# A change to a kernel

A Trainium2 kernel in raw Bass. Each change is traced through the code before it is run; then its result is given, and at the end why.

## The inputs

From the reference program:

~~~python
D_MODEL = 1024
BATCH = 1
SEQ = 512
DEPTH = 2
GRID_W = 64
CTX_LEN = 256
N_MIXERS = 2
N_ATTN_LAYERS = (DEPTH + N_MIXERS - 1) // N_MIXERS
N_RET_LAYERS = DEPTH // N_MIXERS
HEAD_DIM = 64
N_HEADS = D_MODEL // HEAD_DIM
N_KV_HEADS = N_HEADS // 4
GQA_GROUP = N_HEADS // N_KV_HEADS
WINDOW = 128
ATTN_BLOCK = 128
ATTN_PROJ = (N_HEADS + 2 * N_KV_HEADS) * HEAD_DIM
RET_HEADS = D_MODEL // 256
RET_QK_DIM = D_MODEL // RET_HEADS
RET_V_DIM = 2 * D_MODEL // RET_HEADS
RET_VWIDTH = 2 * D_MODEL
RET_CHUNK = 128
RET_PROJ = 2 * D_MODEL + 2 * RET_VWIDTH
D_FF = -(-8 * D_MODEL // (3 * 256)) * 256
ROPE_BASE = 10000.0
EPS = 1e-6
NEG_INF = -1e30
N_GROUPS = 4
GROUP_W = D_MODEL // N_GROUPS
HEADS = 4
HEAD_DIM_2 = GROUP_W // HEADS
CHUNK = 128
DIFF_QK = HEAD_DIM_2 // 2
ROT_HALF = DIFF_QK // 2
ROPE_THETA = 10000.0
Q_BLOCK = 128
D_FF_2 = 2816
G_AU, G_AV, G_BX, G_BB, G_BC, G_CF, G_DQ, G_DK, G_DV = range(9)
IN_COLS = 9 * GROUP_W
KV_COL0 = G_DK * GROUP_W
def setup_inputs(seed=0):
    out = dict(first_inputs(seed))
    for name, value in second_inputs(seed + 1).items():
        if name != "x":
            out[name + "_2"] = value
    return out
def setup_inputs(seed=0):
    import zlib
    import numpy as np
    out = dict(_drawn_inputs(seed))
    spreads = {}
    factors = {'norm1_g': 6.986,
     'norm2_g': 5.839,
     'attn_q_norm': 8.0,
     'attn_k_norm': 8.0,
     'attn_sink': 8.0,
     'ret_gn_g': 8.0,
     'norm1_g_2': 5.331,
     'norm2_g_2': 26.606,
     'gmlp_bs_2': 64.0,
     'lambda_q1_2': 41.89,
     'lambda_k1_2': 5.937,
     'lambda_q2_2': 119.643,
     'lambda_k2_2': 8.0,
     'subln_g_2': 200.0,
     'final_g_2': 23.787,
     'gmlp_ws_2': 2.704}
    for name, (base, spread) in spreads.items():
        noise = np.random.default_rng([zlib.crc32(name.encode()), seed]).standard_normal(out[name].shape)
        drawn = base * np.exp(spread * noise) if base else spread * noise
        out[name] = jnp.asarray(drawn.astype(out[name].dtype))
    for name, factor in factors.items():
        out[name] = (out[name] * factor).astype(out[name].dtype)
    return out
~~~

## The kernel

This version passes the check below. Parts that the changes do not touch are left out, as marked.

~~~python
from contextlib import ExitStack
import concourse.bass as bass
from concourse import mybir
import numpy as np
ALU = mybir.AluOpType
ACT = mybir.ActivationFunctionType
F32 = mybir.dt.float32
F32R = mybir.dt.float32r
BF16 = mybir.dt.bfloat16
AX = mybir.AxisListType.X
P = 128
D = 1024
KT = D // P
S = 512
L = 256
T = S + L
# ... lines 17 to 40 left out
    def up(self, name, event, by=1):
        h = self.handle(name)
        self.n[name] += by
        self.values[name, event] = self.n[name]
        return h, by
# ... lines 46 to 48 left out
def plan_units():
    units, first = [], {}
    def add(key, tensor, indices, n):
# ... lines 52 to 67 left out
class Memory:
# ... lines 69 to 72 left out
        self.HH = t("HH", [P, KT, T], F32R)
        self.HL = t("HL", [P, KT, T], F32R)
# ... lines 75 to 84 left out
        self.ONE = t("ONE", [P, P])
# ... lines 86 to 89 left out
        self.PS = [ctx.enter_context(nc.psum_tensor(f"PS{b}", [P, 1024], F32)) for b in range(4)]
# ... lines 91 to 113 left out
    def feed_forward(self):
# ... lines 115 to 121 left out
        self.top = top
        self.TT = [t(f"TT{i}", [P, T]) for i in range(5)]
        self.RS = t("RS", [P, T])
# ... lines 125 to 134 stand in the diff
        self.aSQ = t("aSQ", [P, T])
        self.aRI = t("aRI", [P, T])
        self.aT2 = t("aT2", [P, S])
        self.aKF = t("aKF", [P, T])
        self.aCOS = t("aCOS", [P, S])
        self.aSIN = t("aSIN", [P, S])
        self.aBD = t("aBD", [P, P])
# ... lines 142 to 153 stand in the diff
        t = self.tile
        self.rQ = t("rQ", [P, 2, S])
        self.rK = t("rK", [P, 2, T])
# ... lines 157 to 201 left out
def bank(ps, m):
    return ps[m // 2][:, 512 * (m % 2):512 * (m % 2) + 512]
def flat(t, a, b):
# ... lines 205 to 210 stand in the diff
        PE.wait_ge(*on("w_lo", u))
        if after:
            PE.wait_ge(*on(*after))
        hi, lo = src
        for k in range(nk):
            if ready:
                PE.wait_ge(*on(ready[0], (*ready[1:], k)))
            for i, (w, h) in enumerate(((WH, hi), (WH, lo), (WL, hi))):
                for a, b, _ in segs:
                    mm = PE.matmul(dst[:, a:b], w[u % 2][:, k * P:(k + 1) * P], h[:, k, a:b],
                                   start=(k == 0 and i == 0), stop=(k == nk - 1 and i == 2))
        mm.then_inc(*on.up("product", u))
    def product_rows(u, nk, k0, width, tiles, dst, first, last, ready=None):
# ... lines 224 to 232 left out
    def ada_sum(l, nb, buf, before):
        for half in range(2):
            PE.wait_ge(*on(f"ada_load{half}", (l, nb)))
# ... lines 236 to 240 left out
            mm.then_inc(*on.up("ada_sum", (l, nb, half)))
    def ada_turn(l, nb, ev):
        PE.wait_ge(*on("ada_copied", (l, nb)))
# ... lines 244 to 246 left out
        mm.then_inc(*on.up("ada_turned", (l, nb)))
    def before_part(l, nb):
        return (l, nb - 1) if nb else (l - 1, NA - 1) if l else None
    def mean_square(tag, segs, summed):
        if summed:
            PE.wait_ge(*on("squared", (tag, KT - 1)))
            PE.wait_ge(*on("square_summed", (tag, KT - 2)))
            for i, t in enumerate((M.WK[2], M.WK[1])):
                for a, b, _ in segs:
                    mm = PE.matmul(PS[2][:, a:b], M.ONE[:, :], t[:, a:b], start=(i == 0), stop=(i == 1))
            mm.then_inc(*on.up("mean_square", tag))
            return
        for k in range(KT):
            PE.wait_ge(*on("squared", (tag, k)))
            for a, b, _ in segs:
                mm = PE.matmul(PS[2][:, a:b], M.ONE[:, :], M.WK[k % 2][:, a:b], start=(k == 0), stop=(k == KT - 1))
            if k < KT - 1:
                mm.then_inc(*on.up("square_taken", (tag, k)))
        mm.then_inc(*on.up("mean_square", tag))
# ... lines 266 to 272 stand in the diff
    def feed_forward(l, ada):
        segs = segments(l)
        gate = "gate_taken" if l < 2 else "gate_taken_conv"
# ... lines 276 to 296 left out
    def attention():
        u = FIRST["qkv"]
        buf = (flat(M.aV, 0, 8).rearrange("p (a n) -> p a n", a=4), M.aAR)
        for n in range(10):
            half = n % 2
# ... lines 302 to 310 left out
            if n < 8:
                ada_turn(0, A0 + n, M.aKF)
        PE.wait_ge(*on("rms", ("q", 9)))
        for half in range(2):
# ... lines 315 to 374 stand in the diff
        for h in range(4):
            u = FIRST["ret"] + 16 * h
            after = ("r_out", (h - 1, 3)) if h else None
            product(u, PS[0], (HH, HL), KT, IMG, after, ("h_lo", "1a") if h == 0 else None)
            product(u + 1, PS[1], (HH, HL), KT, IMG)
            product(u + 2, PS[2], (HH, HL), KT, ALL)
            product(u + 3, PS[3], (HH, HL), KT, ALL)
            for e in range(2):
                product(u + 4 + e, PS[e][:, 512:1024], (HH, HL), KT, IMG)
# ... lines 384 to 417 left out
            for n in range(4):
                half = n % 2
# ... lines 420 to 431 left out
    def mixers(l):
# ... lines 433 to 485 left out
        for b in range(3 if n > S else 2):
            nm, k0 = (6, 0) if b < 2 else (2, S)
            qs, m0, w = (M.dQS, 0, T) if b < 2 else (M.Z[:, 10:12, S:T], 4, L)
# ... lines 489 to 531 left out
    for nb in range(A0):
# ... lines 533 to 550 left out
def scalar_program(AC, M, on, FIRST, UNITS):
    PS, X, HH, MOD = M.PS, M.X, M.HH, M.MOD
    COPY, SQUARE, IDENT, EXP = ACT.Copy, ACT.Square, ACT.Identity, ACT.Exp
    def refill(u):
# ... lines 555 to 560 left out
        AC.activation(M.WH[u % 2][:, 0:n], M.WR[u % 2][:, 0:n], COPY).then_inc(*on.up("w_hi", u))
    def ada_copy(l, nb, ev):
        AC.wait_ge(*on("ada_sum", (l, nb, 1)))
        if nb:
            AC.wait_ge(*on("ada_turned", (l, nb - 1)))
        AC.activation(ev, M.acc, COPY).then_inc(*on.up("ada_copied", (l, nb)))
    def rsqrt(tag, dst, var, tmp, ready):
        AC.wait_ge(*on(*ready))
        AC.activation(dst, var, ACT.Abs_reciprocal_sqrt, bias=M.EPSC[:, 0:1]).then_inc(*on.up("rsqrt", tag))
        AC.wait_ge(*on("rsqrt", tag))
        AC.activation(tmp, dst, SQUARE, scale=0.5 ** 0.5).then_inc(*on.up("rsqrt_half", tag))
# ... lines 572 to 578 left out
    def norm(tag, l, which, segs):
        n = segs[-1][1]
        rsqrt(tag, M.RI[:, 0:n], PS[2][:, 0:n], M.RS[:, 0:n], ("mean_square", tag))
        for k in range(KT):
            if k in (3, 6):
                AC.wait_ge(*on("h_pool", (tag, k)))
                AC.activation(HH[:, k, 0:n], M.TT[3 + (k == 6)][:, 0:n], COPY).then_inc(*on.up("h_hi", (tag, k)))
# ... lines 586 to 599 left out
    def feed_forward(l, ada, tag):
        n = segments(l)[-1][1]
        SG, HF = M.WK[0], M.WK[1]
        for ch in range(CH):
            up, down = FIRST["up", l, ch], FIRST["down", l, ch]
            for j in range(FC):
# ... lines 606 to 615 left out
                else:
                    AC.activation(SG[:, 0:n], PS[0][:, 0:n], COPY, scale=M.CW[:, l - 2, jj, 1:2]).then_inc(*on.up("conv_mid", (l, jj)))
# ... lines 618 to 621 left out
                AC.activation(M.DH[:, j, 0:n], HF[:, 0:n], COPY).then_inc(*on.up("d_hi", (l, jj)))
            for m in range(KT):
                refill(down + m + 2)
                if ch == CH - 1 and tag:
                    AC.wait_ge(*on("x_down", (l, ch, m)))
                    if m > 1:
                        AC.wait_ge(*on("square_summed", (tag, m - 2)))
# ... lines 629 to 635 stand in the diff
            if n:
                AC.wait_ge(*on("rope", n - 1))
            AC.activation(raw[:, :], PS[half][:, 0:T], COPY).then_inc(*on.up("q_raw", n))
            AC.activation(M.aSQ[:, :], PS[half][:, 0:T], SQUARE).then_inc(*on.up("q_squared", n))
            refill(u + n + 2)
            if n < 8:
                ada_copy(0, A0 + n, M.aKF[:, 0:512])
# ... lines 643 to 646 left out
            if n == 9:
                AC.wait_ge(*on("k_lo", (0, 1, 1)))
            dst = M.aQ[:, n, S:T] if n < 8 else M.aKF[:, 0:L]
            AC.activation(dst, raw[:, S:T], COPY).then_inc(*on.up("rope_ctx", n))
            if n < 8:
                continue
            AC.wait_ge(*on("rope", n))
            AC.wait_ge(*on("rope_ctx", n))
# ... lines 655 to 706 stand in the diff
            u = FIRST["ret"] + 16 * h
            for i in range(4):
                refill(u + 2 + i)
            AC.wait_ge(*on("product", u + 3))
            for a in range(2):
                AC.activation(M.rK[:, a, S:T], PS[2 + a][:, S:T], COPY).then_inc(*on.up("rK_ctx", (h, a)))
# ... lines 713 to 716 left out
            for n in range(4):
                refill(u + 8 + n)
                if n == 0:
                    lf, lb = M.LG[:, h:h + 1], M.LG[:, h + 4:h + 5]
                    AC.wait_ge(*on("r_dist", (h, 1)))
                    AC.activation(M.rDC[:, :], M.rDC[:, :], EXP, scale=lf).then_inc(*on.up("r_decay_exp", (h, 0)))
                    AC.activation(M.rTMP, M.rTMP, EXP, scale=lb).then_inc(*on.up("r_decay_exp", (h, 1)))
            AC.wait_ge(*on("product", u + 9))
            for m in (0, 2, 4):
                AC.activation(M.rV[:, m, :], vb[m], COPY).then_inc(*on.up("rV", (h, m)))
            for e in range(4):
                d = PS[2 - e // 2][:, 512 * (e % 2):512 * (e % 2) + 512]
                AC.wait_ge(*on("r_values", (h, e)))
                AC.activation(M.rO[:, e, :], d, COPY).then_inc(*on.up("r_copied", (h, e)))
# ... lines 731 to 740 left out
            for e in range(4):
                AC.wait_ge(*on("y", (h, e)))
                AC.activation(M.rYH[:, e, :], M.rO[:, e, :], COPY).then_inc(*on.up("y_hi", (h, e)))
            for n in range(4):
                refill(u + 14 + n)
    def mixers(l):
# ... lines 747 to 753 left out
        for m in range(nt):
            AC.activation(M.AV[:, m, :], bank(PS, m)[:, 0:L], ACT.Gelu_apprx_tanh).then_inc(*on.up("av_gelu", (l, m)))
        AC.wait_ge(*on("lambda_dots", l))
        AC.activation(M.LAM[:, 0:2], M.LAM[:, 0:2], EXP).then_inc(*on.up("lambda_exp", l))
        for i in range(12):
            refill(u + 4 + i)
            AC.wait_ge(*on("product", u + 2 + i))
            AC.activation(Z[:, i, 0:n], PS[i % 2][:, 0:n], COPY).then_inc(*on.up("z_copied", (l, i)))
        refill(u + 16)
        AC.wait_ge(*on("product", u + 14))
        AC.activation(M.DK[:, 0, :], PS[0][:, 0:T], COPY).then_inc(*on.up("z_copied", (l, 12)))
# ... lines 765 to 767 left out
        for q, t in enumerate((T1, T2)):
            mm = nt // 2
            AC.activation(t[:, 0:mm * L], flat(M.AV, q * mm, (q + 1) * mm), SQUARE).then_inc(*on.up("av_squared", (l, q)))
# ... lines 771 to 773 left out
        AC.activation(M.DK[:, 1, :], PS[1][:, 0:T], COPY).then_inc(*on.up("z_copied", (l, 13)))
        for v in range(2):
            refill(u + 18 + v)
            AC.wait_ge(*on("conv_product", (l, v)))
            AC.activation(T2[:, 0:n], T1[:, 0:n], COPY, scale=M.SW[:, v, 1:2]).then_inc(*on.up("sconv_mid", (l, v)))
        AC.wait_ge(*on("product", u + 17))
        for m in range(6):
            AC.activation(M.DV[:, m, :], bank(PS, m)[:, 0:L], COPY).then_inc(*on.up("dv_copied", (l, m)))
        def features(ms):
            for i, m in enumerate(ms):
                AC.wait_ge(*on("dft_features", (l, m)))
                AC.activation(M.Y[:, i, :, :], PS[i % 2][:, :].rearrange("p (t d) -> p t d", t=2)[:, :, 0:2 * P],
                              COPY).then_inc(*on.up("dft_copied", (l, m)))
        features(range(4))
        AC.wait_ge(*on("sconv", (l, 1)))
        for t, zt in ((0, 0), (1, 1), (2, 4), (3, 5)):
            AC.activation(HH[:, t, 0:n], Z[:, zt, 0:n], COPY).then_inc(*on.up("mix_hi", (l, t)))
# ... lines 791 to 798 left out
        for b in range(3 if n > S else 2):
            nm = 6 if b < 2 else 2
            w = nm * P
            for step in range(8 + 3):
                i = step
                if i < 8:
                    for mp in range(2):
# ... lines 806 to 810 left out
                        AC.activation(M.dP[mp][i % (3 - mp)][:, 0:w], PS[mp][:, 0:w], EXP, bias=M.dNM[:, i, mp:mp + 1],
                                      scale=32 ** -0.5, accum_out=M.dRL[:, i, mp:mp + 1]).then_inc(*on.up("d_exp", (l, b, i, mp)))
# ... lines 813 to 839 left out
    AC.activation(M.LT[0], M.LT[1], EXP, scale=-1.0).then_inc(*on.up("decay_exp", 0))
    for nb in range(A0):
# ... lines 842 to 872 left out
def vector_program(VE, M, on, FIRST, UNITS):
    PS, X, HH, HL, MOD, SCL = M.PS, M.X, M.HH, M.HL, M.MOD, M.SCL
# ... lines 875 to 881 left out
    def step(ins, event):
        ins.then_inc(*on.up("step", event))
        VE.wait_ge(*on("step", event))
# ... lines 885 to 896 left out
    def newton(tag, dst, var, tmp):
        VE.wait_ge(*on("rsqrt_half", tag))
        step(VE.scalar_tensor_tensor(tmp, var, EPS, tmp, ALU.add, ALU.mult), ("newton", tag))
        VE.scalar_tensor_tensor(dst, tmp, 1.5, dst, ALU.subtract, ALU.mult, reverse0=True).then_inc(*on.up("rms", tag))
# ... lines 901 to 934 left out
    def feed_forward(l, ada):
# ... lines 936 to 938 left out
        for ch in range(CH):
            up, down = FIRST["up", l, ch], FIRST["down", l, ch]
            for j in range(FC):
# ... lines 942 to 959 left out
                VE.tensor_tensor(M.DL[:, j, 0:n], HF[:, 0:n], M.DH[:, j, 0:n].bitcast(F32),
                                 ALU.subtract).then_inc(*on.up("d_lo", (l, ch, j)))
            for m in range(KT):
                refill(down + m + 2)
                VE.wait_ge(*on("product", down + m))
                for a, b, j in segs:
                    i = VE.scalar_tensor_tensor(X[:, m, a:b], PS[m % 2][:, a:b], MOD[:, l, 40 + m, j:j + 1], X[:, m, a:b],
                                                ALU.mult, ALU.add)
                i.then_inc(*on.up("x_down", (l, ch, m)))
        if ada is not None:
            ada_finish(ada, 2, 0, NV)
# ... lines 971 to 978 stand in the diff
            refill(u + n + 2)
            newton(("q", n), M.aRI[:, :], PS[2][:, 0:T], M.aSQ[:, :])
# ... lines 981 to 988 left out
            if n == 9:
                VE.wait_ge(*on("k_hi2", (0, 1, 1)))
            dst = M.aQ[:, n, 0:S] if n < 8 else M.aKF[:, L:T]
# ... lines 992 to 1061 stand in the diff
        VE.wait_ge(*on("table", "retention"))
        VE.memset(M.rON[:, :], 1.0 / 512).then_inc(*on.up("step", "rON"))
        def rope(h, what, pa, pb, dst):
# ... lines 1065 to 1067 left out
            step(VE.tensor_tensor(dst[:, 0, 0:S], T1, T2, ALU.subtract), ("r3", e))
            step(VE.tensor_tensor(T1, pa[:, 0:S], M.rSIN[:, :], ALU.mult), ("r4", e))
            step(VE.tensor_tensor(T2, pb[:, 0:S], M.rCOS[:, :], ALU.mult), ("r5", e))
            VE.tensor_tensor(dst[:, 1, 0:S], T1, T2, ALU.add).then_inc(*on.up("r_rope", e))
        for h in range(4):
# ... lines 1073 to 1112 left out
            for e in range(4):
                VE.tensor_tensor(M.rO[:, e, :], M.rO[:, e, :], PS[0][:, 0:S], ALU.subtract).then_inc(*on.up("r_centred", (h, e)))
# ... lines 1115 to 1117 left out
            for e in range(5):
# ... lines 1119 to 1122 left out
                if e > 0:
                    VE.wait_ge(*on("y_hi", (h, e - 1)))
                    VE.tensor_tensor(M.rYL[:, e - 1, :], M.rO[:, e - 1, :], M.rYH[:, e - 1, :].bitcast(F32),
                                     ALU.subtract).then_inc(*on.up("y_lo", (h, e - 1)))
            for n in range(4):
                half = n % 2
# ... lines 1129 to 1135 left out
    def mixers(l):
# ... lines 1137 to 1148 left out
        VE.tensor_scalar(LAM[:, 2:3], LAM[:, 2:3], lam0, -1.0, ALU.add, ALU.mult).then_inc(*on.up("step", ("lambda", l, 2)))
        VE.tensor_scalar(M.SLG[:, :], M.SLG[:, :], 1.0 - lam0, None, ALU.mult).then_inc(*on.up("step", ("subln", l)))
# ... lines 1151 to 1207 left out
        for b in range(3 if n > S else 2):
# ... lines 1209 to 1214 left out
            for at in range(8 + 1):
# ... lines 1216 to 1223 left out
                if i >= 0:
# ... lines 1225 to 1229 left out
                    VE.scalar_tensor_tensor(p0[:, 0:w], p1[:, 0:w], sums[:, 1:2], p0[:, 0:w], ALU.mult,
                                            ALU.add).then_inc(*on.up("d_prob", (l, b, i)))
# ... lines 1232 to 1283 left out
def pool_program(PO, M, on):
    X, WK = M.X, M.WK
    def squares(tag, n):
        PO.memset(WK[2][:, 0:n], 0.0).then_inc(*on.up("square_summed", (tag, -1)))
        for k in range(KT - 1):
            PO.wait_ge(*on("squared", (tag, k)))
            PO.wait_ge(*on("square_summed", (tag, k - 1)))
            PO.tensor_tensor(WK[2][:, 0:n], WK[2][:, 0:n], WK[k % 2][:, 0:n], ALU.add).then_inc(*on.up("square_summed", (tag, k)))
    def norm(tag, l, which, segs):
        n = segs[-1][1]
        PO.wait_ge(*on("rms", tag))
        for k in (3, 6):
            t = M.TT[3 + (k == 6)]
            PO.tensor_tensor(t[:, 0:n], X[:, k, 0:n], M.RI[:, 0:n], ALU.mult).then_inc(*on.up("h_pool_scaled", (tag, k)))
            PO.wait_ge(*on("h_pool_scaled", (tag, k)))
            for a, b, j in segs:
                i = PO.tensor_scalar(t[:, a:b], t[:, a:b], M.SCL[:, l, which, k, j:j + 1], M.MOD[:, l, 24 * which + k, j:j + 1],
                                     ALU.mult, ALU.add)
            i.then_inc(*on.up("h_pool", (tag, k)))
    def attention():
        PO.wait_ge(*on("table", "attention"))
# ... lines 1305 to 1310 stand in the diff
                PO.wait_ge(*on("r_squared", (h, e)))
                PO.wait_ge(*on("r_gate", (h, e)))
                PO.tensor_tensor(M.rO[:, e, :], M.rO[:, e, :], M.rG[:, e, :], ALU.mult).then_inc(*on.up("r_gated", (h, e)))
    def mixers(l):
        RT = M.mRT
        PO.wait_ge(*on("table", f"mixers{l}"))
        for t in range(4):
            q = M.Z[:, 10 + t, 0:S] if t < 2 else M.DK[:, t - 2, 0:S]
            PO.wait_ge(*on("rope_swapped", (l, t)))
            PO.tensor_tensor(q, q, M.mCOS[:, :], ALU.mult)
            PO.tensor_tensor(RT[:, :], RT[:, :], M.mSIN[:, :], ALU.mult).then_inc(*on.up("rope_sin", (l, t)))
            PO.wait_ge(*on("rope_sin", (l, t)))
# ... lines 1323 to 1329 stand in the diff
    squares("1a", T)
    norm("1a", 1, 0, ALL)
    retention()
    norm("1b", 1, 1, IMG)
    norm("2a", 2, 0, ALL)
    for l in (2, 3):
        segs = segments(l)
        mixers(l)
        PO.wait_ge(*on("mix_lo", (l, 7)))
        squares(f"{l}b", segs[-1][1])
        norm(f"{l}b", l, 1, segs)
        PO.wait_ge(*on("d_lo", (l, 1, FC - 1)))
# ... lines 1342 to 1344 left out
def sync_program(SP, M, on, FIRST, UNITS, dram, out):
    def load(u):
# ... lines 1347 to 1349 left out
        if u > 1:
            SP.wait_ge(*on("w_lo", u - 2))
        SP.dma_start(M.WR[u % 2][:, 0:n], dram[tensor][i]).then_inc(*on.up(f"load{u % 2}", u, 16))
    def ada(l, nb, half, buf, after=None):
        if after is not None:
            SP.wait_ge(*on("ada_sum", (*after, half)))
        SP.dma_start(buf[half], dram["ada"][(nb + l * NA) * 2 + half]).then_inc(*on.up(f"ada_load{half}", (l, nb), 16))
    def table(name, loads):
        for t, src in loads:
            SP.dma_start(t, src).then_inc(*on.up("table", name, 16))
# ... lines 1360 to 1374 left out
    SP.dma_start(M.CW[:, :, :, :], dram["ffnconv"]).then_inc(*on.up("small", 0, 16))
    for t, name in ((M.CIN, "cin"), (M.ADB, "adb"), (M.GN, "gn"), (M.SEL, "sel"), (M.LG, "decay"), (M.FG, "finalg")):
        ap = t[:, :] if len(t.shape) == 2 else t[:].rearrange(
            {3: "p a b -> p (a b)", 4: "p a b c -> p (a b c)"}[len(t.shape)])
        SP.dma_start(ap, dram[name]).then_inc(*on.up("small", 0, 16))
    buf = [t[:, :, :] for t in M.AR0]
    for half in range(2):
        ada(0, 0, half, buf)
    SP.dma_start(M.X[:, :, :], dram["xt"].rearrange("p (k t) -> p k t", k=KT)).then_inc(*on.up("x_load", 0, 16))
    for nb in range(1, A0):
        for half in range(2):
            ada(0, nb, half, buf, (0, nb - 1))
# ... lines 1387 to 1394 stand in the diff
        if n < 8:
            for half in range(2):
                ada(0, A0 + n, half, buf, (0, A0 + n - 1))
        load(u + n + 2)
# ... lines 1399 to 1410 stand in the diff
    u = FIRST["ret"]
    for h in range(4):
        if h:
            SP.wait_ge(*on("r_out", (h - 1, 3)))
        SP.dma_start(M.rDS, dram["dist"]).then_inc(*on.up("r_dist_load", h, 16))
        for n in range(16):
            load(u + 16 * h + n + 2)
    SP.wait_ge(*on("r_out", (3, 3)))
    feed_forward(1, 2)
    SP.wait_ge(*on("x_down", (1, CH - 1, KT - 1)))
    SP.dma_start(M.X[:, :, S:T], dram["xc2"].rearrange("p (k t) -> p k t", k=KT)).then_inc(*on.up("x_load", 1, 16))
    for l in (2, 3):
        SP.wait_ge(*on("h_lo", (f"{l}a", KT - 1)))
# ... lines 1424 to 1427 left out
        SP.dma_start(M.CN[:, :, :, :], dram["dft512"]).then_inc(*on.up("dft", (l, 0), 16))
# ... lines 1429 to 1431 left out
        if l == 2:
            SP.wait_ge(*on("dft_tokens", (l, 0, 1)))
            SP.dma_start(M.CN[:, :, 0, :], dram["dft256"]).then_inc(*on.up("dft", (l, 1), 16))
# ... lines 1435 to 1437 left out
        if l == 2:
            SP.wait_ge(*on("mix_lo", (l, 7)))
        feed_forward(l, 3 if l == 2 else None)
    for k in range(KT):
        SP.wait_ge(*on("final", k))
        SP.dma_start(out[k], M.X[:, k, 0:S]).then_inc(*on.up("stored", k, 16))
    SP.wait_ge(*on("stored", KT - 1))
def rotary(dim, feature):
    f = np.float32
    half = dim // 4
# ... lines 1448 to 1453 left out
def layout(x):
# ... lines 1455 to 1474 left out
    d["ada"] = w.reshape(4, 2, 4, P, 12, 512).transpose(0, 4, 1, 3, 2, 5).reshape(96, P, 4, 512)
    def units(w, kt):
        n = w.shape[1] // P
        return w.reshape(kt, P, n, P).transpose(2, 1, 0, 3).reshape(n, P, kt * P)
    w = a["attn_w_qkv"][0]
    heads = [h for p in range(2) for j in range(4) for h in ((2 * p) * 4 + j, (2 * p + 1) * 4 + j)]
    order = np.concatenate([np.arange(h * 64, h * 64 + 64) for h in heads])
# ... lines 1482 to 1488 stand in the diff
    d["cos64"], d["sin64"] = rotary(64, np.arange(P) % 64)
    r, n = np.arange(P)[:, None], np.arange(3 * P)[None, :]
    mask = []
    for b in range(4):
        key = b * P - P + n
        mask.append(np.where((n >= r) & (n - r <= 2 * P) & (key >= 0) & (key < S), 0.0, -1e31))
    d["mask"] = np.stack(mask, 1).reshape(P, -1).astype(f)
# ... lines 1496 to 1546 left out
def program(shapes, nc_of):
    values = {}
    for final in (False, True):
        nc = nc_of()
        dram = {k: nc.dram_tensor(f"in_{k}", s, F32, kind="ExternalInput").ap() for k, s in shapes.items()}
# ... lines 1552 to 1571 left out
~~~

## The check

Each version is built for the chip and then run in the instruction-level simulator with its race detector on. The run must end, and the outputs must be finite and agree with the reference within bounds. A version can fail by a data race, a semaphore race, a deadlock, NaN or inf, wrong values, a read of memory that it has not written, or a refusal by the build. The simulator fills memory that was never written with NaN and refuses most reads of bytes that still belong to an earlier tile.

## Change 1, to the kernel above

~~~diff
--- before.py
+++ after.py
@@ -125,10 +125,8 @@
         self.RI = t("RI", [P, T])
     def attention(self):
         t = self.tile
-        kc = L + S + 2 * P
         self.aQ = t("aQ", [P, 8, T])
-        self.aK = t("aK", [P, 4, 2, kc], F32R)
-        self.aMKB = t("aMKB", [P, 4, 3 * P], BF16)
+        self.aK = t("aK", [P, 4, 2, T], F32R)
         self.aV = t("aV", [P, 8, L])
         top = self.top
         self.aRAW = [t(f"aR{i}", [P, T]) for i in range(2)]
@@ -142,12 +140,12 @@
         self.aQG = t("aQG", [P, 2])
         self.aAR = t("aAR", [P, 4, 512])
         self.top = top
-        self.aQS = t("aQS", [P, 16, P], F32R)
+        self.aQS = [t(f"aQS{i}", [P, 16, P], F32R) for i in range(2)]
         self.aP = [t(f"aP{i}", [P, NB]) for i in range(3)]
-        self.aPT = [t(f"aPT{i}", [P, 10, P]) for i in range(2)]
+        self.aPT = [t(f"aPT{i}", [P, 5 * P]) for i in range(5)]
         self.aID = t("aID", [P, P])
-        self.aIDB = t("aIDB", [P, P], BF16)
-        self.aSK = t("aSK", [1, 16])
+        self.aMK = t("aMK", [P, 5 * P])
+        self.aSK = t("aSK", [P, 16])
         self.aNM = t("aNM", [P, 16])
         self.aRSM = t("aRSM", [P, 16])
     def retention(self):
@@ -205,6 +203,21 @@
     return t[:, a:b, :].rearrange("p a b -> p (a b)")
 def segments(l):
     return ALL if l in (0, 2) else IMG
+HEADS = 6 * 16
+def keys(b):
+    if b > 3:
+        return [0, 1]
+    return [1 + b] * (b > 0) + [2 + b, 0, 1] + [3 + b] * (b < 3)
+def runs(tiles):
+    out = []
+    for at, k in enumerate(tiles):
+        if out and out[-1][2] == 1 and k == out[-1][1] + 1:
+            out[-1] = (out[-1][0], out[-1][1], 2)
+        else:
+            out.append((at, k, 1))
+    return out
+def value_group(t):
+    return t // 3, t % 3
 def tensor_program(PE, M, on, FIRST):
     PS, HH, HL, WH, WL = M.PS, M.HH, M.HL, M.WH, M.WL
     def product(u, dst, src, nk, segs, after=None, ready=None):
@@ -266,7 +279,7 @@
     def project(l, segs):
         u = FIRST["out", l]
         if l == 0:
-            PE.wait_ge(*on("o_lo", (5, 1)))
+            PE.wait_ge(*on("o_lo", 17))
         for n in range(KT):
             product(u + n, PS[n % 2], (HH, HL), KT, segs, ("x_out", (l, n - 2)) if n > 1 else None,
                     ("mix_lo", l) if l and n == 0 else None)
@@ -315,60 +328,45 @@
             product_rows(u + 10 + half, 4, 4 * half, L, range(6), lambda m: bank(PS, m)[:, 0:L], half == 0, half == 1)
         PE.wait_ge(*on("aV_odd", 5))
         PE.wait_ge(*on("aV", 4))
-        PE.wait_ge(*on("aSK", 0))
-        for b in range(6):
-            local = b < 4
-            nk = 5 if local else 2
-            w = nk * P
-            for step in range(16 + 4):
-                n = step
-                if n < 16:
-                    p, g = n // 8, n % 2
-                    kh, ps = M.aK[:, 2 * p + g, :, :], PS[n % 2]
-                    if n == 0:
-                        PE.wait_ge(*on("q_stacked", (b, 1)))
-                    if (b, n) > (0, 1):
-                        PE.wait_ge(*on("a_exp", (b, n - 2) if n > 1 else (b - 1, 14 + n)))
-                    PE.matmul(ps[:, w:w + 1], M.ONE[0:1, :], M.aSK[:, n:n + 1], start=True, stop=True)
-                    if local:
-                        if (b, n) == (0, 0):
-                            PE.wait_ge(*on("aIDB", 0))
-                        for lo, hi in ((L, 512), (512, w)):
-                            PE.matmul(ps[:, lo:hi], M.aIDB[:, :], M.aMKB[:, b, lo - L:hi - L], start=True, stop=False)
-                        for f in range(2):
-                            for lo, hi in ((L, 512), (512, w)):
-                                PE.matmul(ps[:, lo:hi], M.aQS[:, n, :], kh[:, f, b * P + lo:b * P + hi], start=False, stop=f == 1)
+        for step in range(HEADS + 4):
+            i = step
+            if i < HEADS:
+                b, n = i // 16, i % 16
+                kh, ps = M.aK[:, 2 * (n // 8) + n % 2, :, :], PS[n % 2]
+                if n == 0:
+                    PE.wait_ge(*on("q_stacked", (b, 1)))
+                if i > 1:
+                    PE.wait_ge(*on("a_max", i - 2))
+                for at, k, count in runs(keys(b)):
                     for f in range(2):
-                        mm = PE.matmul(ps[:, 0:L], M.aQS[:, n, :], kh[:, f, 0:L], start=f == 0, stop=f == 1)
-                    mm.then_inc(*on.up("a_scores", (b, n)))
-                n = step - 2
-                if 0 <= n < 16:
-                    g = n % 2
-                    PE.wait_ge(*on("a_prob", (b, n)))
-                    if (b, n) > (0, 1):
-                        PE.wait_ge(*on("a_turned", (b, n - 2) if n > 1 else (b - 1, 14 + n)))
-                    for k in range(nk):
-                        if k == 4 and n:
-                            PE.wait_ge(*on("a_turned4", (b, n - 1)))
-                        out = PS[2][:, (4 * g + k) * P:(4 * g + k + 1) * P] if k < 4 else PS[3][:, g * P:(g + 1) * P]
-                        mm = PE.transpose(out, M.aP[n % 3][:, k * P:(k + 1) * P], M.aID[:, :])
-                    mm.then_inc(*on.up("a_transposed", (b, n)))
-                n = step - 4
-                if n >= 0 and n % 2 == 0:
-                    t, pt = n // 2, M.aPT[(n // 2) % 2]
-                    p, j = t // 4, t % 4
-                    PE.wait_ge(*on("a_turned", (b, n + 1)))
-                    if local:
-                        PE.wait_ge(*on("a_turned4", (b, n + 1)))
-                    if j == 0 and (b, p) > (0, 0):
-                        PE.wait_ge(*on("o_lo", (b, p - 1) if p else (b - 1, 1)))
-                    for k in range(nk):
-                        for g in range(2):
-                            v0 = (2 * p + g) * 64
-                            mm = PE.matmul(PS[3][64 * g:64 * g + 64, 512 + j * P:512 + (j + 1) * P],
-                                           M.aV[:, k if k < 2 else b + k, v0:v0 + 64], M.aPT[t % 2][:, g * nk + k, :],
-                                           start=(k == 0), stop=(k == nk - 1))
-                    mm.then_inc(*on.up("a_values", (b, t)))
+                        mm = PE.matmul(ps[:, at * P:(at + count) * P], M.aQS[b % 2][:, n, :], kh[:, f, k * P:(k + count) * P],
+                                       start=f == 0, stop=f == 1)
+                mm.then_inc(*on.up("a_scores", i))
+            i = step - 2
+            if 0 <= i < HEADS:
+                PE.wait_ge(*on("a_prob", i))
+                if i == 0:
+                    PE.wait_ge(*on("aID", 0))
+                if i > 1:
+                    PE.wait_ge(*on("a_turned", i - 2))
+                for k in range(len(keys(i // 16))):
+                    mm = PE.transpose(PS[2 + i % 2][:, k * P:(k + 1) * P], M.aP[i % 3][:, k * P:(k + 1) * P], M.aID[:, :])
+                mm.then_inc(*on.up("a_transposed", i))
+            i = step - 4
+            if i >= 0 and i % 2 == 0:
+                b, t = i // 16, i % 16 // 2
+                c, r = value_group(t)
+                out = PS[2 + (3 * b + c) % 2][:, (5 + r) * P:(6 + r) * P]
+                PE.wait_ge(*on("a_turned", i + 1))
+                if r == 0 and 3 * b + c > 1:
+                    PE.wait_ge(*on("o_lo", 3 * b + c - 2))
+                tiles = keys(b)
+                for k, kt in enumerate(tiles):
+                    for g in range(2):
+                        v0 = (2 * (t // 4) + g) * 64
+                        mm = PE.matmul(out[64 * g:64 * g + 64, :], M.aV[:, kt, v0:v0 + 64], M.aPT[(i + g) % 5][:, k * P:(k + 1) * P],
+                                       start=(k == 0), stop=(k == len(tiles) - 1))
+                mm.then_inc(*on.up("a_values", i // 2))
     def retention():
         vb = [bank(PS, m) for m in range(6)]
         PE.wait_ge(*on("table", "retention"))
@@ -629,7 +627,6 @@
                     square(tag, m, n)
     def attention():
         u = FIRST["qkv"]
-        AC.wait_ge(*on("aMKB", 1))
         for n in range(10):
             half, raw = n % 2, M.aRAW[n % 2]
             AC.wait_ge(*on("product", u + n))
@@ -655,52 +652,50 @@
             for g in range(2):
                 own, other = slice(64 * g, 64 * g + 64), slice(64 - 64 * g, 128 - 64 * g)
                 kg = M.aK[:, 2 * half + g, :, :]
-                for i, (a, b, z) in enumerate(((0, L, 0), (L, T, P))):
-                    AC.activation(kg[own, 0, a + z:b + z], M.aKF[own, a:b], COPY).then_inc(*on.up("k_hi", (half, g, i)))
-                    AC.activation(kg[other, 1, a + z:b + z], M.aKF[own, a:b], COPY).then_inc(*on.up("k_hi2", (half, g, i)))
+                for i, (a, b) in enumerate(((0, L), (L, T))):
+                    AC.activation(kg[own, 0, a:b], M.aKF[own, a:b], COPY).then_inc(*on.up("k_hi", (half, g, i)))
+                    AC.activation(kg[other, 1, a:b], M.aKF[own, a:b], COPY).then_inc(*on.up("k_hi2", (half, g, i)))
         for v in range(2):
             refill(u + 12 + v)
         AC.wait_ge(*on("product", u + 11))
         for m in (0, 2, 4):
-            AC.activation(M.aV[:, m + 3 if m < 4 else m - 4, :], bank(PS, m)[:, 0:L], COPY).then_inc(*on.up("aV", m))
-        def stack(b, step):
-            q0 = b * P
-            for g in range(2):
-                own = slice(64 * g, 64 * g + 64)
-                dst = M.aQS[:].rearrange("p (t g) n -> p g t n", g=2)
-                AC.activation(dst[own, g], M.aQ[own, :, q0:q0 + P], COPY).then_inc(*on.up("q_hi", (b, g)))
+            AC.activation(M.aV[:, m + 2 if m < 4 else m - 4, :], bank(PS, m)[:, 0:L], COPY).then_inc(*on.up("aV", m))
+        def stack(b, g):
+            own = slice(64 * g, 64 * g + 64)
+            dst = M.aQS[b % 2][:].rearrange("p (t g) n -> p g t n", g=2)
+            if b > 1:
+                AC.wait_ge(*on("a_scores", 16 * b - 17))
+            AC.activation(dst[own, g], M.aQ[own, :, b * P:(b + 1) * P], COPY).then_inc(*on.up("q_hi", (b, g)))
         AC.wait_ge(*on("aV_odd", 5))
         AC.wait_ge(*on("q_t1", 9))
-        stack(0, None)
-        for b in range(6):
-            nk = 5 if b < 4 else 2
-            w, nb = nk * P, min(nk, 4)
-            for step in range(16 + 4):
-                n = step
-                if n < 16:
-                    AC.wait_ge(*on("a_max", (b, n)))
-                    if (b, n) > (0, 2):
-                        AC.wait_ge(*on("a_transposed", (b, n - 3) if n > 2 else (b - 1, 13 + n)))
-                    AC.activation(M.aP[n % 3][:, 0:w + 1], PS[n % 2][:, 0:w + 1], EXP, bias=M.aNM[:, n:n + 1], scale=0.125,
-                                  accum_out=M.aRSM[:, n:n + 1]).then_inc(*on.up("a_exp", (b, n)))
-                if step == 15 and b < 5:
-                    AC.wait_ge(*on("a_scores", (b, 15)))
-                    stack(b + 1, b)
-                n = step - 2
-                if 0 <= n < 16:
-                    g, pt = n % 2, M.aPT[(n // 2) % 2]
-                    AC.wait_ge(*on("a_transposed", (b, n)))
-                    t = n // 2
-                    if (b, t) > (0, 1):
-                        AC.wait_ge(*on("a_values", (b, t - 2) if t > 1 else (b - 1, 6 + t)))
-                    AC.activation(pt[:, g * nk:g * nk + nb, :], PS[2][:, 4 * g * P:(4 * g + nb) * P].rearrange(
-                        "p (a b) -> p a b", b=P), COPY).then_inc(*on.up("a_turned", (b, n)))
-                n = step - 4
-                if n >= 0 and n % 8 == 6:
-                    p = n // 8
-                    AC.wait_ge(*on("a_values", (b, 4 * p + 3)))
-                    AC.activation(HH[:, 4 * p:4 * p + 4, b * P:(b + 1) * P], PS[3][:, 512:1024].rearrange(
-                        "p (a b) -> p a b", b=P), COPY).then_inc(*on.up("o_hi", (b, p)))
+        for g in range(2):
+            stack(0, g)
+        for step in range(HEADS + 6):
+            i = step
+            if i < HEADS:
+                b, n = i // 16, i % 16
+                w = len(keys(b)) * P
+                AC.wait_ge(*on("a_max", i))
+                AC.wait_ge(*on("a_sink", i))
+                AC.activation(M.aP[i % 3][:, 0:w + 1], M.aP[i % 3][:, 0:w + 1], EXP, bias=M.aNM[:, n:n + 1], scale=-1.0,
+                              accum_out=M.aRSM[:, n:n + 1]).then_inc(*on.up("a_exp", i))
+                if n in (4, 9) and b < 5:
+                    stack(b + 1, n // 9)
+            i = step - 5
+            if i >= 0 and i % 2 == 0:
+                b, t = i // 16, i % 16 // 2
+                c, r = value_group(t)
+                if r == 2 or t == 7:
+                    AC.wait_ge(*on("a_values", i // 2))
+                    AC.activation(HH[:, 3 * c:t + 1, b * P:(b + 1) * P], PS[2 + (3 * b + c) % 2][:, 5 * P:(6 + r) * P].rearrange(
+                        "p (a b) -> p a b", b=P), COPY).then_inc(*on.up("o_hi", 3 * b + c))
+            i = step - 2
+            if 0 <= i < HEADS:
+                w = len(keys(i // 16)) * P
+                AC.wait_ge(*on("a_transposed", i))
+                if i > 4:
+                    AC.wait_ge(*on("a_values", (i - 5) // 2))
+                AC.activation(M.aPT[i % 5][:, 0:w], PS[2 + i % 2][:, 0:w], COPY).then_inc(*on.up("a_turned", i))
     def retention():
         vb = [bank(PS, m) for m in range(6)]
         for h in range(4):
@@ -971,8 +966,6 @@
     def attention():
         u = FIRST["qkv"]
         VE.wait_ge(*on("table", "attention"))
-        for i in range(2):
-            VE.tensor_copy(M.aMKB[:, 2 * i:2 * i + 2, :].rearrange("p b n -> p (b n)"), M.aRAW[i][:, :]).then_inc(*on.up("aMKB", i))
         T1 = M.aSQ[:, 0:S]
         for n in range(10):
             half, raw, gain = n % 2, M.aRAW[n % 2], M.aQG[:, n // 8:n // 8 + 1]
@@ -992,70 +985,66 @@
             VE.tensor_tensor(dst, T1, M.aT2[:, :], ALU.add).then_inc(*on.up("rope", n))
             if n == 7:
                 ada_finish(0, 2, 4 * A0, NV)
-                for t in (M.aK[:, :, :, L:L + P].bitcast(F32), M.aK[:, :, :, L + P + S:].bitcast(F32), M.aV[:, 2, :], M.aV[:, 7, :]):
-                    i = VE.memset(t, 0.0)
-                i.then_inc(*on.up("k_padded", 0))
             if n < 8:
                 continue
             VE.wait_ge(*on("rope", n))
             for g in range(2):
                 own, other = slice(64 * g, 64 * g + 64), slice(64 - 64 * g, 128 - 64 * g)
                 kg = M.aK[:, 2 * half + g, :, :]
-                for i, (a, b, z) in enumerate(((0, L, 0), (L, T, P))):
-                    hi = kg[own, 0, a + z:b + z].bitcast(F32)
+                for i, (a, b) in enumerate(((0, L), (L, T))):
+                    hi = kg[own, 0, a:b].bitcast(F32)
                     VE.wait_ge(*on("k_hi", (half, g, i)))
-                    VE.tensor_tensor(kg[own, 1, a + z:b + z], M.aKF[own, a:b], hi, ALU.subtract)
-                    VE.tensor_tensor(kg[other, 0, a + z:b + z], M.aKF[own, a:b], hi, ALU.subtract).then_inc(*on.up("k_lo", (half, g, i)))
+                    VE.tensor_tensor(kg[own, 1, a:b], M.aKF[own, a:b], hi, ALU.subtract)
+                    VE.tensor_tensor(kg[other, 0, a:b], M.aKF[own, a:b], hi, ALU.subtract).then_inc(*on.up("k_lo", (half, g, i)))
         for v in range(2):
             refill(u + 12 + v)
         VE.wait_ge(*on("product", u + 11))
         for m in (1, 3, 5):
-            VE.tensor_copy(M.aV[:, m + 3 if m < 4 else m - 4, :], bank(PS, m)[:, 0:L]).then_inc(*on.up("aV_odd", m))
+            VE.tensor_copy(M.aV[:, m + 2 if m < 4 else m - 4, :], bank(PS, m)[:, 0:L]).then_inc(*on.up("aV_odd", m))
         VE.wait_ge(*on("aV", 4))
         VE.wait_ge(*on("q_t1", 9))
-        VE.wait_ge(*on("aID", 0))
-        VE.tensor_copy(M.aIDB[:, :], M.aID[:, :]).then_inc(*on.up("aIDB", 0))
-        VE.tensor_scalar(M.aSK[:, :], M.aSK[:, :], 8.0 * D, None, ALU.mult).then_inc(*on.up("aSK", 0))
-        def stack(b):
-            q0 = b * P
-            dst = M.aQS[:].rearrange("p (t g) n -> p g t n", g=2)
-            for g in range(2):
-                own, other = slice(64 * g, 64 * g + 64), slice(64 - 64 * g, 128 - 64 * g)
-                VE.wait_ge(*on("q_hi", (b, g)))
-                VE.tensor_tensor(dst[other, g], M.aQ[own, :, q0:q0 + P], dst[own, g].bitcast(F32),
-                                 ALU.subtract).then_inc(*on.up("q_stacked", (b, g)))
-        stack(0)
-        for b in range(6):
-            nk = 5 if b < 4 else 2
-            w = nk * P
-            for at in range(16 + 4):
-                n = at
-                if n < 16:
-                    VE.wait_ge(*on("a_scores", (b, n)))
-                    step(VE.reduce_max(M.aNM[:, n:n + 1], PS[n % 2][:, 0:w + 1], AX), ("a_max", b, n))
-                    VE.tensor_scalar(M.aNM[:, n:n + 1], M.aNM[:, n:n + 1], -0.125, None, ALU.mult).then_inc(*on.up("a_max", (b, n)))
-                if at == 15 and b < 5:
-                    stack(b + 1)
-                n = at - 1
-                if 0 <= n < 16:
-                    VE.wait_ge(*on("a_exp", (b, n)))
-                    step(VE.reciprocal(M.aRSM[:, n:n + 1], M.aRSM[:, n:n + 1]), ("a_sum", b, n))
-                    VE.tensor_scalar(M.aP[n % 3][:, 0:w], M.aP[n % 3][:, 0:w], M.aRSM[:, n:n + 1], None,
-                                     ALU.mult).then_inc(*on.up("a_prob", (b, n)))
-                n = at - 2
-                if 0 <= n < 16 and nk > 4:
-                    g, pt, t = n % 2, M.aPT[(n // 2) % 2], n // 2
-                    VE.wait_ge(*on("a_transposed", (b, n)))
-                    if (b, t) > (0, 1):
-                        VE.wait_ge(*on("a_values", (b, t - 2) if t > 1 else (b - 1, 6 + t)))
-                    VE.tensor_copy(pt[:, g * nk + 4, :], PS[3][:, g * P:(g + 1) * P]).then_inc(*on.up("a_turned4", (b, n)))
-                n = at - 4
-                if n >= 0 and n % 8 == 6:
-                    p = n // 8
-                    o = HH[:, 4 * p:4 * p + 4, b * P:(b + 1) * P]
-                    VE.wait_ge(*on("o_hi", (b, p)))
-                    VE.tensor_tensor(HL[:, 4 * p:4 * p + 4, b * P:(b + 1) * P], PS[3][:, 512:1024].rearrange(
-                        "p (a b) -> p a b", b=P), o.bitcast(F32), ALU.subtract).then_inc(*on.up("o_lo", (b, p)))
+        VE.memset(M.aMK[:, P:4 * P], 0.0)
+        VE.wait_ge(*on("mask", 0))
+        VE.tensor_scalar(M.aSK[:, :], M.aSK[:, :], -1.0, None, ALU.mult).then_inc(*on.up("aSK", 0))
+        VE.wait_ge(*on("aSK", 0))
+        def stack(b, g):
+            own, other = slice(64 * g, 64 * g + 64), slice(64 - 64 * g, 128 - 64 * g)
+            dst = M.aQS[b % 2][:].rearrange("p (t g) n -> p g t n", g=2)
+            VE.wait_ge(*on("q_hi", (b, g)))
+            VE.tensor_tensor(dst[other, g], M.aQ[own, :, b * P:(b + 1) * P], dst[own, g].bitcast(F32),
+                             ALU.subtract).then_inc(*on.up("q_stacked", (b, g)))
+        for g in range(2):
+            stack(0, g)
+        for at in range(HEADS + 6):
+            i = at
+            if i < HEADS:
+                b, n = i // 16, i % 16
+                w = len(keys(b)) * P
+                VE.wait_ge(*on("a_scores", i))
+                m0 = P if b == 0 or b > 3 else 0
+                if i > 2:
+                    VE.wait_ge(*on("a_transposed", i - 3))
+                VE.tensor_tensor_reduce(M.aP[i % 3][:, 0:w], PS[n % 2][:, 0:w], M.aMK[:, m0:m0 + w], -0.125,
+                                        M.aSK[:, n:n + 1], ALU.add, ALU.min, M.aNM[:, n:n + 1]).then_inc(*on.up("a_max", i))
+            i = at - 1
+            if 0 <= i < HEADS:
+                b, n = i // 16, i % 16
+                w = len(keys(b)) * P
+                VE.wait_ge(*on("a_exp", i))
+                step(VE.reciprocal(M.aRSM[:, n:n + 1], M.aRSM[:, n:n + 1]), ("a_sum", i))
+                VE.tensor_scalar(M.aP[i % 3][:, 0:w], M.aP[i % 3][:, 0:w], M.aRSM[:, n:n + 1], None,
+                                 ALU.mult).then_inc(*on.up("a_prob", i))
+                if n in (4, 9) and b < 5:
+                    stack(b + 1, n // 9)
+            i = at - 5
+            if i >= 0 and i % 2 == 0:
+                b, t = i // 16, i % 16 // 2
+                c, r = value_group(t)
+                if r == 2 or t == 7:
+                    o = slice(3 * c, t + 1)
+                    VE.wait_ge(*on("o_hi", 3 * b + c))
+                    VE.tensor_tensor(HL[:, o, b * P:(b + 1) * P], PS[2 + (3 * b + c) % 2][:, 5 * P:(6 + r) * P].rearrange(
+                        "p (a b) -> p a b", b=P), HH[:, o, b * P:(b + 1) * P].bitcast(F32), ALU.subtract).then_inc(*on.up("o_lo", 3 * b + c))
     def retention():
         vb = [bank(PS, m) for m in range(6)]
         T1, T2, DC, TMP, DS = M.rAT[:, 0, :], M.rAT[:, 1, :], M.rDC[:, :], M.rTMP, M.rDS
@@ -1305,6 +1294,12 @@
         for n in range(10):
             PO.wait_ge(*on("q_normed", n))
             PO.tensor_tensor(M.aSQ[:, 0:S], M.aRAW[n % 2][:, 0:S], M.aCOS[:, :], ALU.mult).then_inc(*on.up("q_t1", n))
+        PO.wait_ge(*on("aSK", 0))
+        for i in range(HEADS):
+            w, n = len(keys(i // 16)) * P, i % 16
+            if i > 2:
+                PO.wait_ge(*on("a_transposed", i - 3))
+            PO.tensor_copy(M.aP[i % 3][:, w:w + 1], M.aSK[:, n:n + 1]).then_inc(*on.up("a_sink", i))
     def retention():
         for h in range(4):
             for e in range(4):
@@ -1323,7 +1318,7 @@
             PO.tensor_tensor(q, q, RT[:, :], ALU.add).then_inc(*on.up("roped", (l, t)))
     norm("0a", 0, 0, ALL)
     attention()
-    PO.wait_ge(*on("o_lo", (5, 1)))
+    PO.wait_ge(*on("o_lo", 17))
     squares("0b", T)
     norm("0b", 0, 1, ALL)
     PO.wait_ge(*on("d_lo", (0, 1, FC - 1)))
@@ -1387,8 +1382,7 @@
     load(0)
     load(1)
     table("attention", ((M.aCOS[:, :], dram["cos64"]), (M.aSIN[:, :], dram["sin64"]), (M.aBD[:, :], dram["bd64"]),
-                        (M.aQG[:, :], dram["qkgain"]), (M.aRAW[0][:, :], dram["mask"][:, 0:T]),
-                        (M.aRAW[1][:, :], dram["mask"][:, T:2 * T])))
+                        (M.aQG[:, :], dram["qkgain"])))
     u = FIRST["qkv"]
     buf = (M.aV[:, :, :].rearrange("p (a b) n -> p a (b n)", b=2), M.aAR[:, :, :])
     for n in range(12):
@@ -1399,12 +1393,14 @@
     SP.wait_ge(*on("aV_odd", 5))
     SP.wait_ge(*on("aV", 4))
     SP.wait_ge(*on("q_t1", 9))
-    for t, name in ((M.aID, "ident"), (M.aSK, "sink")):
-        SP.dma_start(t[:, :], dram[name]).then_inc(*on.up("aID", 0, 16))
+    for t, src in ((M.aSK[:, :], dram["sink"]), (M.aMK[:, 0:P], dram["mask"][:, 3 * P:4 * P]),
+                   (M.aMK[:, 4 * P:5 * P], dram["mask"][:, 5 * P:6 * P])):
+        SP.dma_start(t, src).then_inc(*on.up("mask", 0, 16))
+    SP.dma_start(M.aID[:, :], dram["ident"]).then_inc(*on.up("aID", 0, 16))
     u = FIRST["out", 0]
     for n in range(KT):
         load(u + n + 2)
-    SP.wait_ge(*on("o_lo", (5, 1)))
+    SP.wait_ge(*on("o_lo", 17))
     feed_forward(0, 1)
     SP.wait_ge(*on("h_lo", ("1a", KT - 1)))
     table("retention", ((M.rCOS[:, :], dram["cos256"]), (M.rSIN[:, :], dram["sin256"]), (M.rGG[:, :], dram["gngain"])))
@@ -1482,7 +1478,7 @@
     wv = w[:, 1280:].reshape(2, 4, P, L).transpose(0, 2, 1, 3).reshape(2, P, UNIT)
     d["wqkv"] = np.concatenate([units(w[:, order], KT), units(w[:, 1024:1280], KT), wv], 0)
     d["wo0"] = units(a["attn_w_o"][0][order], KT)
-    d["sink"] = a["attn_sink"][0][heads].reshape(1, 16)
+    d["sink"] = np.broadcast_to(a["attn_sink"][0][heads].reshape(1, 16), (P, 16))
     d["qkgain"] = np.stack([np.tile(a["attn_q_norm"][0], 2), np.tile(a["attn_k_norm"][0], 2)], 1)
     d["bd64"] = np.kron(np.eye(2, dtype=f), np.full((64, 64), 1 / 64, f))
     d["ident"] = np.eye(P, dtype=f)
~~~

### Trace

1. Hunks, in order.
- Memory: `aK` becomes `[P,4,2,T]`, `aMKB` and `aIDB` go, `aQS` is doubled, `aPT` becomes five `[P,640]` tiles, `aMK` is new and `aSK` grows to 128 rows.
- Helpers `HEADS`=96, `keys`, `runs` and `value_group` are added.
- `project` waits `o_lo` 17.
- PE attention loop is rewritten: scores in PS[0]/PS[1], transposes in PS[2+i%2] columns 0:640, values in PS[2+(3b+c)%2] columns 640:1024.
- ACT: `aMKB` wait dropped, `aV` order changed, `stack`, exp, `o_hi` and `a_turned` rewritten.
- VE: padding memsets dropped, new `aMK`/`aSK` preparation, `tensor_tensor_reduce`, `o_lo`.
- Pool: `a_sink` copies, and `o_lo` 17.
- SP: table loses the mask loads; new `mask` and `aID` loads; `o_lo` 17.
- layout: sink is broadcast to 128 rows.

2. Space. Base: `aK` falls 8192 bytes and `aMKB` 3072, so −11264. The first overlay (`aRAW` to `aAR`) is about 30216 bytes. The second is now about 16384+7692+12800+512+2560+192 = 40140, where it was about 27084. The maximum moves from about 30216 to about 40140, about +9924, less 11264: the total shrinks by about 1.3 KiB. Addresses of `aV`, `aCOS` and `aAR` shift down; whether the early loads now meet `AR0` or `TT` depends on left-out lines, so this stays unjudged.

3. Keys and masks. `keys(0)`=[2,0,1,3], with runs (0,2,1),(1,0,2),(3,3,1). `keys(1)`=[2,3,0,1,4], runs (0,2,2),(2,0,2),(4,4,1). `keys(3)`=[4,5,0,1]. Column runs are 0:256, 256:512, 512:640, or 0:128, 128:384, 384:512 in block 0, so no matmul crosses column 512. Each run finishes f=0 and f=1 before the next `start`, so clearing a bank's bits loses no open sum. Mask: `aMK` is [previous, 0,0,0, next]. b=1 uses m0=0, w=640; b=0 uses m0=128, w=512, ending in the next-tile mask; b=3 uses columns 0:512; b=4 only zeros. All line up with `keys`. `aV` slots: m=0..3 go to 2..5, m=4,5 to 0,1, which matches `M.aV[:, kt`.

4. Softmax. Read by its operand order, the reduce gives aP = −0.125·(score+mask), with the minimum seeded by −sink, so `aNM` is minus the maximum. EXP with scale −1 gives exp(score/8 − max); masked entries are +1.25e30 before the scale and end at 0. The sink column holds −sink, giving exp(sink − max). Only one tensor input is in PSUM. `aMK` zeros are followed on VE by `VE.wait_ge(*on("aSK", 0))` on a later VE instruction, and `mask` covers the three DMAs.

5. `aP` and `aQS` reuse. VE and Pool both wait `a_transposed` i−3 before writing aP[i%3]; for i=16 that is 13. The old sink column 512, now inside w=640, was read by exp 13, before `a_prob` 13, before transpose 13. ACT waits both `a_max` and `a_sink`. For `aQS`, `stack(2,g)` waits `a_scores` 15, the last reader of aQS[0]; `stack(1,g)` writes the untouched other buffer. `stack(b + 1, n // 9)` at n=4 and 9 gives g=0 and 1 before block b+1 begins. PS[0]/PS[1] now have VE as only reader, and `a_max` i−2 frees them.

6. `aPT`: head i writes aPT[i%5] after `a_values` (i−5)//2. For i=5 that is pair 0, heads 0 and 1, and aPT[0] held head 0; for i=6 pair 0 holds head 1. Right. Value reads `(i + g) % 5` agree.

7. Deadlock question. At ACT step s, `o_hi` for i=s−5 waits values of that pair, which PE issues at step i+4 (or i+4 = s−1) after `a_turned` i+1 = s−4, issued at ACT step s−2. No cycle appears. PE waiting `o_lo` 3b+c−2 at a group's first t is several steps after that group finished. `o_lo` runs 0..17, so 17 is the last.

8. PSUM banks of PS[2] and PS[3]. Each is 1024 fp32, so two banks: 0:512 and 512:1024. A five-key head puts its fifth transpose in 512:640, in the upper bank, the same one that holds the value columns `(5 + r) * P`, 640 to 1024. Does anything keep ACT's read of 512:640 away from PE's value writes? Block 0 has w=512 and stays in the lower bank, so no meeting there.

9. Middle trip, block 1, PE step 26. Transposes are i=24: block 1, five keys, PS[2], columns 0:640, then `a_transposed` 24. Next, in the same step, values for i=22: b=1, t=3, `value_group(3)`=(1,0), 3b+c=4, so `out` = PS[2] columns 640:768, full partitions. Its waits are `on("a_turned", i + 1)` = 23 and `o_lo` 2. Nothing waits `a_turned` 24.

10. ACT for head 24: waits `a_transposed` 24 and `a_values` (24−5)//2 = 9, then reads `PS[2 + i % 2][:, 0:w]`, PS[2] 0:640. The value matmuls are pair 11, so `a_values` 9 does not order them. Other paths: ACT step 26 first issues exp 26, which needs `a_max` 26 and so `a_scores` 26, issued by PE before these values. No edge runs either way. PE writes the upper bank of PS[2] while ACT reads that bank on the same partitions, at different columns.

11. Are disjoint columns harmless? The Trainium skill's PSUM page says no: two engines touching one bank and quadrant at once collide whatever the columns, and guarding must go by bank. The removed code held to this: `if k == 4 and n: PE.wait_ge(*on("a_turned4", (b, n - 1)))` protected the other half of a shared bank, and values had a bank to themselves. Both went in this hunk.

12. The same gap shows elsewhere. `o_hi`/`o_lo` read 640:1024 of PS[2+(3b+c)%2] in blocks 1 and 2, while transposes there wait only `a_turned` i−2 and write 512:640 of the same bank. For group 4 (t=5, i=26, PS[2]), `o_hi` runs at ACT step 31, around PE's transposes of head 28 at step 30 and after; no wait on `o_lo` stands before them.

13. Weighing. Values, masks, semaphore counts and slot reuse come out right. The upper bank of PS[2]/PS[3] is shared by the fifth transpose, ACT's turned copy and the value sums, with nothing that orders the value sums against the turned copy of the head just transposed, first in block 1. The absent edge holds on every schedule, so the race detector should report a PSUM bank conflict. Smaller doubts are the operand rules of `tensor_tensor_reduce` and the shifted addresses against unseen tiles. The forecast is a data race on a PSUM bank.

Verdict before the run: it fails with a data race (chance of passing: 8 in 100).

### Result

The version failed with a data race.

~~~text
PsumBankConflict: PSUM bank conflict (core 0): Activation READ(PS2) and the earlier PE WRITE(PS2) both use PSUM bank 5, partitions 0-31, and nothing orders them: the earlier instruction is PE instruction #1050 and engine Activation is only synchronized with PE instructions through #1043.
Prior Instruction I-1382 :  PE Matmult out=[dt.float32@PS2_set+768:[[1024, 64], [1, 128]]] in=[dt.float32@aPT4_96_set+384:[[640, 128], [1, 128]], dt.float32@aV_75_set+896:[[2048, 128], [1, 64]]] start_tensor_calc=False stop_tensor_calc=True tile_size=(128, 64) tile_position=(0, 0) 
Current Instruction I-19523 : ACT Activation wait:S[a_values]>=6 out=[dt.float32@aPT1_93_set:[[640, 128], [1, 640]]] in=[dt.float32@PS2_set:[[1024, 128], [1, 640]], 0, 1, 0] func=ActivationFunctionType.Copy  update:S[a_turned]++1
~~~

## Trying a fix

Steps 9 and 10 found this gap, one pair early. Bank 5 is the upper half of PS2: PE #1050, column 768, is pair 7; Activation, `a_values` >= 6, turns head 16. Both that order and step 12's `o_lo` order before fifth transposes must be supplied.

~~~diff
--- before.py
+++ after.py
@@ -350,4 +350,7 @@
                 if i > 1:
                     PE.wait_ge(*on("a_turned", i - 2))
+                if len(keys(i // 16)) > 4:
+                    m = (i - 1) // 2
+                    PE.wait_ge(*on("o_lo", 3 * (m // 8) + value_group(m % 8)[0] - 1))
                 for k in range(len(keys(i // 16))):
                     mm = PE.transpose(PS[2 + i % 2][:, k * P:(k + 1) * P], M.aP[i % 3][:, k * P:(k + 1) * P], M.aID[:, :])
@@ -358,5 +361,5 @@
                 c, r = value_group(t)
                 out = PS[2 + (3 * b + c) % 2][:, (5 + r) * P:(6 + r) * P]
-                PE.wait_ge(*on("a_turned", i + 1))
+                PE.wait_ge(*on("a_turned", min(i + 2, HEADS - 1)))
                 if r == 0 and 3 * b + c > 1:
                     PE.wait_ge(*on("o_lo", 3 * b + c - 2))
~~~

Values now follow the turned copy of the head just transposed, and five-key transposes follow the last finished group's `o_lo`, starting with `o_lo` 1 for head 16. Both waited events need only PE work already issued: at the latest scores of that step, for `a_turned` also its transposes, and values one step back. No cycle appears and no space or count changes. What remains is a later fault that the early stop hid, in numerics or in overlaid tiles, so passing is likely but not sure. Chance of passing: 80 in 100.

The patched version passed the check.

The run confirms that the patched version meets no conflict in the simulator; it was not run on a chip. Neither wait was tested alone. The order exceeds the need: values in blocks 3 to 5 also wait `min(i + 2, HEADS - 1)`, though no upper-bank copy is near, and head 17 waits group 2 of the other tensor. The cause's "one pair early" is false: the trace's pair 11 is four pairs after pair 7.

## Why change 1 failed

Ordering of PSUM accesses by different engines goes by bank and quadrant, not by column: the message and the Trainium skill's PSUM page agree on it. Before the change the value sums had a bank that no transpose wrote, and `o_lo` guarded its reuse. That page measures a TensorE write overlapping a ScalarE read as error 1004 with wrong data, so a chip would be harmed when they overlap (not run).

The trace in hindsight. Steps 9 to 11 decided it, with the right cause.

Step 8 is false in "Block 0 has w=512 and stays in the lower bank, so no meeting there": block 0's last value sums lie in the upper bank of PS[2], and head 16's read meets them. Steps 9 and 10 trace a real but later instance.

Step 12's second fault is real by the printed waits, though the failing run did not reach it. Its "in blocks 1 and 2" leaves out block 0's group 2, read at ACT step 19 while head 18 is transposed at PE step 20. Its head 28 is no instance: those transposes precede pair 13's sums in PE's own order, and `o_hi` waits `a_values` 13. For group 4 the unordered head is 30, at PE step 32: its waits are `a_turned` 28 and `a_prob` 30 (the step's "wait only" omits `a_prob`), and neither depends on that `o_hi` or `o_lo`. The patched version orders both: head 18 waits `o_lo` 2 and head 30 waits `o_lo` 4.

Step 4 took the operand order of `tensor_tensor_reduce` as read, and step 2 left addresses open; the patched version keeps both unchanged and passes. Step 2's 7692 bytes rest on an unprinted NB.

To carry over. When a PSUM tile grows past 512 fp32 columns, or accumulators are packed beside it, list every engine's access per 2 KiB bank. Then look for an order, direct or through the waits of other engines, between every two accesses by different engines that share that bank and a 32-partition quadrant, two reads included. Look in both directions, and also across the block boundary where the width changes.
